# A change to a kernel

A Trainium2 kernel in Tile for eight cores. Each change is traced through the code before it is run; then its result is given, and at the end why.

## The inputs

From the reference program:

~~~python
D_MODEL = 1024
BATCH = 1
SEQ = 1024
DEPTH = 1
D_PLE = 256
D_FF = 2816
MLSTM_HEADS = 4
MLSTM_HEAD_DIM = 128
MLSTM_WIDTH = MLSTM_HEADS * MLSTM_HEAD_DIM
GMLP_HEADS = 4
GMLP_HEAD_DIM = 128
GMLP_WIDTH = GMLP_HEADS * GMLP_HEAD_DIM
MIX_WIDTH = MLSTM_WIDTH + GMLP_WIDTH
CHUNK = 128
CONV_WIDTH = 4
N_NORMS = 8
EPS = 1e-6
IN_COLS = 4 * MLSTM_WIDTH + 2 * MLSTM_HEADS + 2 * GMLP_WIDTH
kernel_name = "hybrid_mlstm_gmlp_macaron_block"
_first_inputs = setup_float32
_narrow_inputs = setup_float32
~~~

The reference program's inputs, by name, type and shape, before any split over the cores:

~~~text
x: bfloat16 [1, 1024, 1024]
p: bfloat16 [1, 1, 1024, 256]
ffn1_gu: bfloat16 [1, 1024, 5632]
ffn1_down: bfloat16 [1, 2816, 1024]
ffn2_gu: bfloat16 [1, 1024, 5632]
ffn2_down: bfloat16 [1, 2816, 1024]
w_in: bfloat16 [1, 1024, 3080]
conv_w: bfloat16 [1, 4, 1024]
conv_b: bfloat16 [1, 1024]
b_if: bfloat16 [1, 8]
mh_norm_g: bfloat16 [1, 512]
gmlp_ln_g: bfloat16 [1, 512]
gmlp_ln_b: bfloat16 [1, 512]
w_spatial: bfloat16 [1, 4, 128, 128]
b_spatial: bfloat16 [1, 4, 128]
w_out: bfloat16 [1, 1024, 1024]
w_ple: bfloat16 [1, 256, 1024]
w_ple_gate: bfloat16 [1, 1024, 1024]
norm_g: bfloat16 [1, 8, 1024]
~~~

## The kernel

This version passes the check below. Parts that the changes do not touch are left out, as marked.

~~~python
import functools
import numpy as np
import ml_dtypes
import concourse.bass as bass
from concourse import mybir
from concourse.kernels.custom_comms.operand import DstId, remote_transfer
from concourse.libnrt import PhysicalAddress, get_dma_mask_from_physical, logical_to_physical_core_id
F32 = mybir.dt.float32
BF = mybir.dt.bfloat16
A = mybir.AluOpType
AF = mybir.ActivationFunctionType
P = 128
EPS = 1e-6
NEG = -1e30
HID = 1408
QK = 128.0 ** -0.5
HALVES = (slice(0, 512), slice(512, 1024))
def input_shard_spec():
    return {"p": (None, None, ("hbm", "core_a", "core_b"), None)}
@functools.cache
def _phys(parity):
    return [logical_to_physical_core_id(c, parity, trn_type="TRN2") for c in range(128)]
def _route(arm, rank):
    me = arm.logical
    ph = _phys(arm.node_id_4 & 1)
    to = ph[me - me % 8 + rank]
    mask = get_dma_mask_from_physical(ph[me], to)
    return DstId(rid=arm.pa.rid, pnc=PhysicalAddress.from_phys(to).pnc), mask
def _tables():
    i = np.arange(P)
    ident = np.eye(P)
    ones = np.ones((P, P))
    upper = (i[:, None] <= i[None, :]).astype(np.float64)
    last = np.zeros((P, P))
    last[P - 1] = 1.0
    f32 = np.concatenate([ident, ones, upper, last], 1).astype(np.float32)
    neg_ts = np.where(i[None, :] > i[:, None], NEG, 0.0)
    neg_st = np.where(i[:, None] > i[None, :], NEG, 0.0)
    bf = np.concatenate([ident, ones, neg_ts, neg_st], 1).astype(ml_dtypes.bfloat16)
    pair = np.arange(8)[:, None] // 2
    before = np.arange(4)[None, :] < pair
    core = np.concatenate([np.where(before, 0.0, NEG), before * 1.0, (pair == 0) * 1.0, (pair > 0) * 1.0], 1)
    return f32, bf, core.astype(np.float32)
def kernel(tc, ins, outs):
    nc = tc.nc
    f32_np, bf_np, core_np = _tables()
    t_f32 = nc.inline_tensor(f32_np, name="tab_f32")
    t_bf = nc.inline_tensor(bf_np, name="tab_bf")
    t_core = nc.inline_tensor(core_np, name="tab_core")
    out = outs[0]
    SYNC = mybir.DependencyInfo(mybir.DependencyClass.Sync, mybir.DependencyReason.DATA)
    with (
        tc.sbuf_pool(name="const", bufs=1) as cp,
        tc.sbuf_pool(name="wts", bufs=1) as wp,
        tc.sbuf_pool(name="act", bufs=1) as ap_,
        tc.sbuf_pool(name="rot", bufs=2) as rp,
        tc.sbuf_pool(name="one", bufs=1) as r1,
        tc.psum_pool(name="ps", bufs=4) as pp,
    ):
        stream = [0]
        def psum(shape, dt=F32):
            return pp.tile(shape, dt, name="bank", tag=f"bank{stream[0]}")
        def rot(shape, dt, name):
            return (rp if name in ("sg", "dg") else r1).tile(shape, dt, name=name, tag=f"{name}{stream[0]}")
        recv1 = [ap_.tile([P, 1024], BF, name=f"recv1_{t}") for t in range(2)]
        recv3 = [ap_.tile([P, 1024], BF, name=f"recv3_{t}") for t in range(2)]
        recv5 = ap_.tile([P, 1024], BF, name="recv5")
        halo_in = [ap_.tile([P, 8, 8, 3], BF, name=f"halo_in{t}") for t in range(2)]
        stat_in = [ap_.tile([P, 8, 6], F32, name=f"stat_in{t}") for t in range(2)]
        st_in = [ap_.tile([P, 8, 2, 129], BF, name=f"st_in{t}") for t in range(2)]
        shared = [*recv1, *recv3, recv5, *halo_in, *stat_in, *st_in]
        j_sp = nc.sync.partition_id()
        j_dv = nc.vector.partition_id()
        j_pe = nc.tensor.partition_id()
        pid_g = nc.gpsimd.partition_id()
        jj = j_sp % 2
        rows = cp.tile([P, P], BF, name="rows")
        nc.vector.memset(rows[:], 0.0)
        nc.scalar.dma_start(out=rows[0:64, :], in_=ins["norm_g"][0].rearrange("n (k c) -> (n k) c", c=P))
        cbf = cp.tile([P, 4 * P], BF, name="cbf")
        nc.scalar.dma_start(out=cbf[:], in_=t_bf[:, :])
        ident = cbf[:, 0:P]
        ones_bf = cbf[:, P:2 * P]
        neg_ts = cbf[:, 2 * P:3 * P]
        neg_st = cbf[:, 3 * P:4 * P]
        loads = []
        def load(dst, src, limit=0):
            ins_ = nc.sync.dma_start(out=dst, in_=src)
            if limit and len(loads) >= limit:
                tc.add_manual_dep(ins_.ins, loads[-limit].ins.name, SYNC, reason="few loads in flight")
            loads.append(ins_)
        CH = [(c * 256, 256 if c < 5 else 128) for c in range(6)]
        def load_gu(gu, c, limit=0):
            gv = gu[0].rearrange("(k p) n -> p k n", p=P)
            o, w = CH[c]
            wt = wp.tile([P, 8, 2, w], BF, name=f"gu{c}")
            for s in range(2):
                load(wt[:, :, s, :], gv[:, :, bass.ds(jj * HID + (s * 2816 + o), w)], limit)
            return wt
        def load_dn(down, c, limit=0):
            kk = 2 if c < 5 else 1
            wt = wp.tile([P, kk, 1024], BF, name=f"dn{c}")
            load(wt[:], down[0, bass.ds(jj * HID + c * 256, kk * P), :].rearrange("(k p) n -> p k n", p=P), limit)
            return wt
        x_sb = [ap_.tile([P, 1024], BF, name=f"x{t}") for t in range(2)]
        def load_x(t):
            load(x_sb[t][:], ins["x"][0, bass.ds((j_sp // 2) * P + t * 512, P), :])
        load_x(0)
        w1 = [load_gu(ins["ffn1_gu"], 0)]
        load_x(1)
        w1.append(load_gu(ins["ffn1_gu"], 1))
        cf = cp.tile([P, 4 * P], F32, name="cf")
        identf, onesf, upperf, lastf = (cf[:, i * P:(i + 1) * P] for i in range(4))
        corem = cp.tile([P, 10], F32, name="corem")
        bif = cp.tile([P, 2, 2], BF, name="bif")
        lnb_bc = cp.tile([P, 256], BF, name="lnb_bc")
        bsp = cp.tile([1, 2, P], BF, name="bsp")
        cbr = cp.tile([1, 2, 256], BF, name="cbr")
        wsp = cp.tile([P, 2, P], BF, name="wsp")
        p_sb = cp.tile([P, 256], BF, name="p_sb")
        gbc = {n: cp.tile([P, 1024], BF, name=f"gbc{n}", tag=f"gbc{n % 4}") for n in (1, 3, 5, 7)}
        w1 += [load_gu(ins["ffn1_gu"], c) for c in (2, 3)]
        load(gbc[1][:], ins["norm_g"][:, 1, :].partition_broadcast(P))
        w1 += [load_gu(ins["ffn1_gu"], c) for c in (4, 5)]
        cwv = ins["conv_w"][0].rearrange("t (s f) -> t s f", s=2)
        for s in range(2):
            for m in range(2):
                r0 = 64 + (s * 2 + m) * 4
                load(rows[r0:r0 + 4, :], cwv[:, s, bass.ds(jj * 256 + m * P, P)])
        for n, r0 in (("mh_norm_g", 80), ("gmlp_ln_g", 82)):
            load(rows[r0:r0 + 2, :], ins[n][:, bass.ds(jj * 256, 256)].rearrange("o (m c) -> (o m) c", m=2))
        load(cf[:], t_f32[:, :])
        d1 = [load_dn(ins["ffn1_down"], c) for c in range(6)]
        load(corem[:], t_core[bass.ds(j_sp, 1), :].partition_broadcast(P))
        load(bif[:], ins["b_if"].rearrange("o (g h) -> o g h", g=2)[:, :, bass.ds(jj * 2, 2)].partition_broadcast(P))
        wi = ins["w_in"][0].rearrange("(k p) n -> p k n", p=P)
        w_if = wp.tile([P, 8, 2, 2], BF, name="w_if")
        for s in range(2):
            load(w_if[:, :, s, :], wi[:, :, bass.ds(jj * 2 + (2048 + 4 * s), 2)], 3)
        w_qk = wp.tile([P, 8, 512], BF, name="wa")
        w_ou = wp.tile([P, 8, 512], BF, name="wb")
        w_vv = wp.tile([P, 8, 512], BF, name="wc")
        for wt, offs in ((w_vv, (1024, 2568)), (w_qk, (0, 512)), (w_ou, (1536, 2056))):
            for s in range(2):
                load(wt[:, :, s * 256:(s + 1) * 256], wi[:, :, bass.ds(jj * 256 + offs[s], 256)], 3)
        load(cbr[:], ins["conv_b"].rearrange("o (s f) -> o s f", s=2)[:, :, bass.ds(jj * 256, 256)], 3)
        load(lnb_bc[:], ins["gmlp_ln_b"][:, bass.ds(jj * 256, 256)].partition_broadcast(P), 3)
        load(bsp[:], ins["b_spatial"][:, bass.ds(jj * 2, 2), :], 3)
        load(wsp[:], ins["w_spatial"][0].rearrange("g t s -> t g s")[:, bass.ds(jj * 2, 2), :], 3)
        w_o = wp.tile([P, 4, 1024], BF, name="w_o")
        for s in range(2):
            load(w_o[:, s * 2:(s + 1) * 2, :], ins["w_out"][0, bass.ds(jj * 256 + s * 512, 256), :].rearrange("(k p) n -> p k n", p=P), 2)
        load(gbc[3][:], ins["norm_g"][:, 3, :].partition_broadcast(P), 2)
        w2 = [load_gu(ins["ffn2_gu"], c, 2) for c in range(6)]
        d2 = [load_dn(ins["ffn2_down"], c, 2) for c in range(6)]
        load(p_sb[:], ins["p"][0, 0], 2)
        for n in (5, 7):
            load(gbc[n][:], ins["norm_g"][:, n, :].partition_broadcast(P), 2)
        w_pl = wp.tile([P, 2, 1024], BF, name="w_pl", tag="wc")
        load(w_pl[:], ins["w_ple"][0].rearrange("(k p) n -> p k n", p=P), 2)
        gview = ins["w_ple_gate"][0].rearrange("(k p) n -> p k n", p=P)
        w_pg = []
        for h in range(2):
            wt = wp.tile([P, 8, 512], BF, name=("wa", "wb")[h])
            load(wt[:], gview[:, :, h * 512:(h + 1) * 512], 2)
            w_pg.append(wt)
        neghalf = cp.tile([P, 4], F32, name="neghalf")
        nc.vector.memset(neghalf[:], -0.5)
        euler = cp.tile([P, 16], F32, name="euler")
        nc.vector.memset(euler[:], float(np.e))
        one4 = cp.tile([P, 4], F32, name="one4")
        nc.vector.memset(one4[:], 1.0)
        ident32 = cp.tile([P, P], BF, name="ident32")
        nc.vector.tensor_scalar(ident32[:], ident, 32.0, None, A.mult)
        def rsqrt_into(r, s):
            nc.gpsimd.tensor_tensor(r, s, neghalf[:, 0:r.shape[-1]], A.pow)
        def exp_small(r, s, n):
            nc.gpsimd.tensor_tensor(r, euler[:, 0:n], s, A.pow)
        def halves_rstd(ss, tag):
            tmp = rot([P, 1], F32, f"tmp_{tag}")
            nc.vector.tensor_scalar(tmp[:], ss[:, 0:1], ss[:, 1:2], 1024 * EPS, A.add, A.add)
            r = rot([P, 1], F32, f"r_{tag}")
            rsqrt_into(r[:], tmp[:])
            return r
        def sumsq(src, tag):
            ss = rot([P, 2], F32, f"ss_{tag}")
            for h, sl in enumerate(HALVES):
                junk = rot([P, 512], BF, "junk")
                nc.scalar.activation(junk[:], src[:, sl], AF.Square, accum_out=ss[:, h:h + 1])
            return ss
        def norm_T(h_sb, gcol, dst, tag):
            r = halves_rstd(sumsq(h_sb, tag), tag)
            dg = rot([P, P], BF, "dg")
            nc.vector.tensor_scalar(dg[:], ident32[:], r[:], None, A.mult)
            for q in range(2):
                ps = psum([P, 4, P])
                for k in range(4):
                    kk = q * 4 + k
                    nc.tensor.matmul(ps[:, k, :], lhsT=h_sb[:, kk * P:(kk + 1) * P], rhs=dg[:], start=True, stop=True)
                gs = gcol[:, q * 4:(q + 1) * 4].unsqueeze(2).broadcast_to([P, 4, P])
                nc.vector.tensor_tensor(dst[:, q * 4:(q + 1) * 4, :], ps[:], gs, A.mult)
        gT_ps = psum([P, 64], BF)
        nc.tensor.transpose(gT_ps[:], rows[0:64, :], ident[0:64, 0:64])
        cols_g = cp.tile([P, 64], F32, name="cols_g")
        nc.vector.tensor_copy(cols_g[:], gT_ps[:])
        def gcol(n):
            return cols_g[:, n * 8:(n + 1) * 8]
        hT1, hT2 = (ap_.tile([P, 11, 2 * P], BF, name=f"hT{i}", tag="hT") for i in (1, 2))
        def gu_unit(xT, ws, m0, dst):
            n = 2 if m0 < 10 else 1
            wt = ws[m0 // 2]
            ps = psum([P, 2, n, P])
            for s in range(2):
                for mi in range(n):
                    for k in range(8):
                        nc.tensor.matmul(ps[:, s, mi, :], lhsT=wt[:, k, s, mi * P:(mi + 1) * P], rhs=xT(k), start=(k == 0), stop=(k == 7))
            sg = rot([P, 2, P], F32, "sg")
            nc.scalar.activation(sg[:, 0:n, :], ps[:, 0], AF.Sigmoid)
            nc.vector.tensor_tensor(sg[:, 0:n, :], sg[:, 0:n, :], ps[:, 0], A.mult)
            nc.vector.tensor_tensor(dst, sg[:, 0:n, :], ps[:, 1], A.mult)
        def rows_matmul(lhs, rhs, nk, h):
            ps = psum([P, 512])
            for k in range(nk):
                nc.tensor.matmul(ps[:], lhsT=lhs(k), rhs=rhs(k, h), start=(k == 0), stop=(k == nk - 1))
            return ps
        def dn_rhs(ds):
            return lambda k, h: ds[k // 2][:, k % 2, HALVES[h]]
        with tc.collective(replica_groups=[list(range(8))], shared_outs=[s[:] for s in shared], sems=18) as cc:
            sems = list(cc.sems)
            def pair_send(dst, src):
                sem = sems.pop(0)
                for arm in tc.SwitchCoreId([mybir.EngineType.Pool], n=256):
                    to, mask = _route(arm, arm.logical % 8 ^ 1)
                    cc.remote_dma_fused([remote_transfer(dst_ids=[to], dma_engine_mask=mask, remote_sem=sem.sem, src=src, dst=dst)])
                cc.wait_inc(sem, 16, acquire=[dst], expected_ns=900)
            def broadcast(dst, src, dims):
                sem = sems.pop(0)
                inc = cc.remote_dma_broadcast_einops(dst, src, remote_sem=sem, repeat=f"R p {dims} -> S p R {dims}")
                cc.wait_inc(sem, inc, acquire=[dst])
            def post(y, resid, g, h_out, tag):
                r = halves_rstd(sumsq(y, tag), tag)
                for sl in HALVES:
                    nc.vector.scalar_tensor_tensor(y[:, sl], y[:, sl], r[:], gbc[g][:, sl], A.mult, A.mult)
                    nc.vector.tensor_tensor(h_out[:, sl], y[:, sl], resid(sl), A.add)
            def allreduce_post(lhs, rhs, nk, recv, resid, g, gnext, h_out, xT, tag):
                snd = rot([P, 1024], BF, "snd")
                y = rot([P, 1024], BF, "y")
                for h, sl in enumerate(HALVES):
                    ps = rows_matmul(lhs, rhs, nk, h)
                    nc.scalar.activation(snd[:, sl], ps[:], AF.Copy)
                    pair_send(recv[:, sl], snd[:, sl])
                    nc.vector.tensor_tensor(y[:, sl], ps[:], recv[:, sl], A.add)
                post(y, resid, g, h_out, tag)
                norm_T(h_out, gcol(gnext), xT, tag + "n")
            h1 = [ap_.tile([P, 1024], BF, name=f"h1_{t}") for t in range(2)]
            h2 = ap_.tile([P, 2, 1024], BF, name="h2")
            aT, xnT, fT = ([ap_.tile([P, 8, 3 + P], BF, name=f"{n}{t}", tag=f"T{t}") for t in range(2)] for n in ("aT", "xnT", "fT"))
# ... lines 258 to 262 left out
            def mixer_constants():
                rT_ps = psum([P, 20], BF)
                nc.tensor.transpose(rT_ps[:], rows[64:84, :], ident[64:84, 64:84])
                cols = cp.tile([P, 20], F32, name="cols")
                nc.vector.tensor_copy(cols[:], rT_ps[:])
                cdiag = cp.tile([P, 4, 4, P], BF, name="cdiag")
                for c in range(16):
                    nc.vector.tensor_scalar(cdiag[:, c // 4, c % 4, :], ident, cols[:, c:c + 1], None, A.mult)
                wsT = cp.tile([P, 2, P], BF, name="wsT")
                ws_ps = psum([P, 2, P], BF)
                for g in range(2):
                    nc.tensor.transpose(ws_ps[:, g, :], wsp[:, g, :], ident)
                nc.vector.tensor_tensor(wsT[:], ws_ps[:], upperf.unsqueeze(1).broadcast_to([P, 2, P]), A.mult)
                Bc = cp.tile([P, 2, P], F32, name="Bc")
                bc_ps = psum([P, 2, P])
                for g in range(2):
                    nc.tensor.matmul(bc_ps[:, g, :], lhsT=lnb_bc[:, g * P:(g + 1) * P], rhs=wsT[:, g, :], start=True, stop=False)
                    nc.tensor.matmul(bc_ps[:, g, :], lhsT=ones_bf[0:1, :], rhs=bsp[:, g, :], start=False, stop=True)
                nc.vector.tensor_copy(Bc[:], bc_ps[:])
                nc.vector.tensor_scalar(gbc[3][:], gbc[3][:], 32.0, None, A.mult)
                cst.update(cdiag=cdiag, mhg=cols[:, 16:18], lng=cols[:, 18:20], wsT=wsT, Bc=Bc)
            def mixer(t):
                def tile_(shape, name, dt=F32):
                    return ap_.tile(shape, dt, name=f"{name}{t}")
# ... lines 287 to 289 left out
                broadcast(halo_in[t][:], hal[:], "k f")
                psg = psum([P, 4])
                for k in range(8):
                    nc.tensor.matmul(psg[:], lhsT=a[:, k, :], rhs=w_if[:, k].rearrange("p a b -> p (a b)"), start=(k == 0), stop=(k == 7))
                gates = tile_([P, 2, 2], "gates")
                nc.vector.tensor_tensor(gates[:], psg[:].rearrange("p (a b) -> p a b", a=2), bif[:], A.add)
                li, fx = gates[:, 0, :], gates[:, 1, :]
                lf = tile_([P, 2], "lf")
                ga = tile_([P, 2], "ga")
                nc.vector.scalar_tensor_tensor(ga[:], fx, -1.0, fx, A.mult, A.max)
                nc.scalar.activation(ga[:], ga[:], AF.Exp, scale=-1.0)
                nc.scalar.activation(ga[:], ga[:], AF.Ln, bias=1.0)
                nc.vector.scalar_tensor_tensor(lf[:], fx, 0.0, ga[:], A.min, A.subtract)
                psb = psum([P, 2, 2])
                nc.tensor.matmul(psb[:, 0, :], lhsT=upperf, rhs=lf[:], start=True, stop=True)
                nc.tensor.matmul(psb[:, 1, :], lhsT=onesf, rhs=lf[:], start=True, stop=True)
                stat = tile_([P, 6], "stat")
                b_ = tile_([P, 2], "b_")
                gg = tile_([P, 2], "gg")
                nc.vector.tensor_copy(b_[:], psb[:, 0, :])
                nc.vector.tensor_copy(stat[:, 2:4], psb[:, 1, :])
                nc.vector.tensor_tensor(gg[:], li, b_[:], A.subtract)
                dgg = rot([P, 2, P], F32, "dgg")
                for h in range(2):
                    nc.vector.tensor_scalar(dgg[:, h, :], identf, gg[:, h:h + 1], None, A.mult)
                psG = psum([P, 2, P])
                nc.tensor.matmul(psG[:].rearrange("p a b -> p (a b)"), lhsT=onesf, rhs=dgg[:].rearrange("p a b -> p (a b)"), start=True, stop=False)
                for h in range(2):
                    nc.tensor.matmul(psG[:, h, :], lhsT=ident, rhs=neg_ts, start=False, stop=(h == 1))
                Ml = tile_([P, 2], "Ml")
                nc.vector.tensor_reduce(Ml[:], psG[:], mybir.AxisListType.X, A.max)
                dgm = rot([P, 2, P], F32, "dgg")
                for h in range(2):
                    nc.vector.tensor_scalar(dgm[:, h, :], identf, Ml[:, h:h + 1], -1.0, A.mult, A.mult)
                psE = psum([P, 2, P])
                nc.tensor.matmul(psE[:].rearrange("p a b -> p (a b)"), lhsT=onesf, rhs=dgm[:].rearrange("p a b -> p (a b)"), start=True, stop=False)
                for h in range(2):
                    nc.tensor.matmul(psE[:, h, :], lhsT=ident, rhs=neg_st, start=False, stop=(h == 1))
                psm = psum([P, 2])
                nc.tensor.matmul(psm[:], lhsT=lastf, rhs=Ml[:], start=True, stop=True)
                nc.vector.tensor_copy(stat[:, 0:2], psm[:])
                ET = tile_([P, 2, P], "ET")
                for h in range(2):
                    nc.scalar.activation(ET[:, h, :], psE[:, h, :], AF.Exp, bias=gg[:, h:h + 1])
                psv = rows_matmul(lambda k: a[:, k, :], lambda k, h: w_vv[:, k, :], 8, 0)
                vt = tile_([P, 2, 130], "vt", BF)
                nc.vector.memset(vt[:, :, 128:129], 1.0)
                nc.vector.tensor_copy(vt[:, :, 0:128], psv[:, 0:256].rearrange("p (h e) -> p h e", h=2))
                vgf = tile_([P, 256], "vgf")
                nc.scalar.activation(vgf[:], psv[:, 256:512], AF.Erf, scale=0.5 ** 0.5)
                nc.vector.scalar_tensor_tensor(vgf[:], vgf[:], 1.0, psv[:, 256:512], A.add, A.mult)
                nc.vector.tensor_scalar(vgf[:], vgf[:], 0.5, None, A.mult)
                bst = tile_([P, 6], "bst")
# ... lines 343 to 347 left out
                else:
                    hsel = tile_([P, 8, 3], "hsel", BF)
                    nc.vector.tensor_scalar(hsel[:], halo_in[0][:, bass.ds(prev, 1)].squeeze(1), corem[:, 8:9], None, A.mult)
                    nc.vector.scalar_tensor_tensor(aT[1][:, :, 0:3], halo_in[1][:, bass.ds(prev, 1)].squeeze(1), corem[:, 9:10], hsel[:], A.mult, A.add)
                raw = tile_([P, 4, 3 + P], "raw", BF)
                for s in (1, 0):
                    psq = psum([P, 2, 3 + P])
                    for m in range(2):
                        for k in range(8):
                            nc.tensor.matmul(psq[:, m, :], lhsT=w_qk[:, k, (s * 2 + m) * P:(s * 2 + m + 1) * P], rhs=aT[t][:, k, :], start=(k == 0), stop=(k == 7))
                    nc.vector.tensor_copy(raw[:, s * 2:s * 2 + 2, :], psq[:])
                qkT = tile_([P, 4, P], "qkT", BF)
                for s in (1, 0):
                    psc = psum([P, 2, P])
                    for m in range(2):
                        for tap in range(4):
                            nc.tensor.matmul(psc[:, m, :], lhsT=cst["cdiag"][:, s * 2 + m, tap, :], rhs=raw[:, s * 2 + m, tap:tap + P], start=(tap == 0), stop=False)
                        nc.tensor.matmul(psc[:, m, :], lhsT=cbr[:, s, m * P:(m + 1) * P], rhs=ones_bf[0:1, :], start=False, stop=True)
                    sq = rot([P, 2, P], F32, "sg")
                    nc.scalar.activation(sq[:], psc[:], AF.Sigmoid)
                    nc.vector.tensor_tensor(qkT[:, s * 2:s * 2 + 2, :], sq[:], psc[:], A.mult)
                psk = psum([P, 2, P], BF)
                ke = tile_([P, 2, P], "ke", BF)
                psa = psum([P, 2, 129])
                for h in range(2):
                    nc.tensor.transpose(psk[:, h, :], qkT[:, 2 + h, :], ident)
                for h in range(2):
                    nc.vector.tensor_scalar(ke[:, h, :], psk[:, h, :], ET[:, h, 127:128], QK, A.mult, A.mult)
                    nc.tensor.matmul(psa[:, h, :], lhsT=ke[:, h, :], rhs=vt[:, h, 0:129], start=True, stop=True)
                st_out = tile_([P, 2, 129], "st_out", BF)
                nc.vector.tensor_copy(st_out[:], psa[:])
                broadcast(st_in[t][:], st_out[:], "h f")
                psS = psum([P, 2, P])
                for h in range(2):
                    nc.tensor.matmul(psS[:, h, :], lhsT=qkT[:, 2 + h, :], rhs=qkT[:, h, :], start=True, stop=True)
                PT = tile_([P, 2, P], "PT", BF)
                nc.vector.scalar_tensor_tensor(PT[:], psS[:], QK, ET[:], A.mult, A.mult)
                psI = psum([P, 2, 129])
                for h in range(2):
                    nc.tensor.matmul(psI[:, h, :], lhsT=PT[:, h, :], rhs=vt[:, h, 0:129], start=True, stop=True)
                sv = stat_in[t][:].rearrange("p (q w) f -> p w f q", w=2)
                st = tile_([P, 4, 4], "st")
                nc.vector.tensor_copy(st[:], sv[:, bass.ds(par, 1), 0:4, :].squeeze(1))
                pre = tile_([P, 2, 4], "pre")
                for h in range(2):
# ... lines 393 to 418 left out
                nc.vector.tensor_tensor(sm[:], st[:, 2:4, :], indm, A.mult)
                nc.vector.tensor_reduce(Pp[:], sm[:], mybir.AxisListType.X, A.add)
                if t == 1:
                    nc.vector.tensor_tensor(Pp[:], Pp[:], cst["tot"][:], A.add)
                mi = tile_([P, 2], "mi")
                nc.vector.tensor_tensor(mi[:], U2[:], Pp[:], A.add)
                Mt = tile_([P, 2], "Mt")
                nc.vector.tensor_tensor(Mt[:], mi[:], Ml[:], A.max)
                fx_ = tile_([P, 6], "fx")
                nc.vector.tensor_tensor(fx_[:, 0:2], mi[:], Mt[:], A.subtract)
                nc.vector.tensor_tensor(fx_[:, 2:4], Ml[:], Mt[:], A.subtract)
                nc.vector.scalar_tensor_tensor(fx_[:, 4:6], b_[:], -1.0, Mt[:], A.mult, A.subtract)
                fac = tile_([P, 6], "fac")
                exp_small(fac[:], fx_[:], 6)
                tmpI = tile_([P, 2, 129], "tmpI")
                for h in range(2):
                    nc.scalar.activation(tmpI[:, h, :], psI[:, h, :], AF.Copy, scale=fac[:, 2 + h:3 + h])
                pso = psum([P, 4, P])
                for m in range(4):
                    for k in range(8):
# ... lines 439 to 463 left out
                sb = st_in[t][:].rearrange("p (q w) h f -> p q w h f", w=2)
                def combine(dst, weights, q_end, seed=None):
                    for h in range(2):
                        for q in range(q_end):
                            src = sb[:, q, bass.ds(par, 1), h, :].squeeze(1)
                            w = weights[:, h, q:q + 1]
                            last = dst[:, h, :]
                            if q == 0 and seed is None:
                                nc.vector.tensor_scalar(last, src, w, None, A.mult)
                            else:
                                nc.vector.scalar_tensor_tensor(last, src, w, last if q else seed[:, h, :], A.mult, A.add)
# ... lines 475 to 509 left out
                if t == 0:
                    UA = tile_([P, 2], "UA")
# ... lines 512 to 517 left out
                    CA = tile_([P, 2, 129], "CA")
# ... lines 519 to 521 left out
            def ffn1(t):
                norm_T(x_sb[t], gcol(0), xnT[t][:, :, 3:3 + P], f"n0{t}")
                for m0, n in units:
                    gu_unit(lambda k: xnT[t][:, k, 3:3 + P], w1, m0, hT1[:, m0:m0 + n, t * P:(t + 1) * P])
            def after_ffn1(t):
                allreduce_post(lambda k: hT1[:, k, t * P:(t + 1) * P], dn_rhs(d1), 11, recv1[t], lambda sl: x_sb[t][:, sl], 1, 2, h1[t], aT[t][:, :, 3:3 + P], f"f1{t}")
            def after_mixer(t, mixT):
                allreduce_post(lambda k: mixT[:, k, :], lambda k, h: w_o[:, k, HALVES[h]], 4, recv3[t], lambda sl: h1[t][:, sl], 3, 4, h2[:, t], fT[t][:, :, 3:3 + P], f"mx{t}")
            stream[0] = 0
            ffn1(0)
            nc.vector.tensor_scalar(gbc[1][:], gbc[1][:], 16.0, None, A.mult)
            after_ffn1(0)
            mixer_constants()
            mixT = mixer(0)
            after_mixer(0, mixT)
            stream[0] = 1
            ffn1(1)
            after_ffn1(1)
            mixT = mixer(1)
            after_mixer(1, mixT)
            for t in range(2):
                stream[0] = t
                for m0, n in units:
                    gu_unit(lambda k: fT[t][:, k, 3:3 + P], w2, m0, hT2[:, m0:m0 + n, t * P:(t + 1) * P])
            for n, sc in ((5, 16.0), (7, 32.0)):
                nc.vector.tensor_scalar(gbc[n][:], gbc[n][:], sc, None, A.mult)
            pT = cp.tile([P, 2, P], BF, name="pT")
            p_ps = psum([P, 2, P], BF)
            for k in range(2):
                nc.tensor.transpose(p_ps[:, k, :], p_sb[:, k * P:(k + 1) * P], ident)
            nc.vector.tensor_copy(pT[:], p_ps[:])
            stream[0] = 0
            jt = j_pe % 2
            off_o, off_m = (1 - jt) * P, jt * P
            snd5 = rot([P, 1024], BF, "snd")
            for h, sl in enumerate(HALVES):
                ps = rows_matmul(lambda k: hT2[:, k, bass.ds(off_o, P)], dn_rhs(d2), 11, h)
                nc.scalar.activation(snd5[:, sl], ps[:], AF.Copy)
                pair_send(recv5[:, sl], snd5[:, sl])
            y5 = rot([P, 1024], BF, "y")
            for h, sl in enumerate(HALVES):
                ps = rows_matmul(lambda k: hT2[:, k, bass.ds(off_m, P)], dn_rhs(d2), 11, h)
                nc.vector.tensor_tensor(y5[:, sl], ps[:], recv5[:, sl], A.add)
            h3 = ap_.tile([P, 1024], BF, name="h3", tag="x0")
            post(y5, lambda sl: h2[:, bass.ds(par, 1), sl].squeeze(1), 5, h3, "f2")
            eT = ap_.tile([P, 8, P], BF, name="eT", tag="T0")
            norm_T(h3, gcol(6), eT, "f2n")
            pw = ap_.tile([P, 1024], BF, name="pw", tag="x1")
            for h, sl in enumerate(HALVES):
                ps = rows_matmul(lambda k: pT[:, k, :], lambda k, h: w_pl[:, k, HALVES[h]], 2, h)
                nc.vector.tensor_copy(pw[:, sl], ps[:])
            y7 = rot([P, 1024], BF, "y")
            for h, sl in enumerate(HALVES):
                ps = rows_matmul(lambda k: eT[:, k, :], lambda k, h: w_pg[h][:, k, :], 8, h)
                th = rot([P, 512], BF, "junk")
                nc.scalar.activation(th[:], ps[:], AF.Sigmoid)
                nc.vector.tensor_tensor(y7[:, sl], th[:], pw[:, sl], A.mult)
            fin = rot([P, 1024], BF, "snd")
            post(y7, lambda sl: h3[:, sl], 7, fin, "pl")
        every = [wp.tile([P, 8, 512], BF, name=f"every{h}", tag=f"gu{h}") for h in range(2)]
# ... lines 582 to 586 left out
        for h, sl in enumerate(HALVES):
# ... lines 588 to 590 left out
~~~

## The check

Each version is built for the chip and then run in the instruction-level simulator with its race detector on. The run must end, and the outputs must be finite and agree with the reference within bounds. A version can fail by a data race, a semaphore race, a deadlock, NaN or inf, wrong values, a read of memory that it has not written, or a refusal by the build. The simulator fills memory that was never written with NaN and refuses most reads of bytes that still belong to an earlier tile. Tile gives a tile its slot at its first write; tiles of one tag take their slots in the order in which the code first writes them, while other ready work may be reordered; a deadlock over slots is found when the kernel is built.

## Change 1, to the kernel above

~~~diff
--- before.py
+++ after.py
@@ -31,12 +31,9 @@
     ident = np.eye(P)
     ones = np.ones((P, P))
     upper = (i[:, None] <= i[None, :]).astype(np.float64)
-    last = np.zeros((P, P))
-    last[P - 1] = 1.0
-    f32 = np.concatenate([ident, ones, upper, last], 1).astype(np.float32)
+    f32 = np.concatenate([ident, ones, upper], 1).astype(np.float32)
     neg_ts = np.where(i[None, :] > i[:, None], NEG, 0.0)
-    neg_st = np.where(i[:, None] > i[None, :], NEG, 0.0)
-    bf = np.concatenate([ident, ones, neg_ts, neg_st], 1).astype(ml_dtypes.bfloat16)
+    bf = np.concatenate([ident, ones, neg_ts], 1).astype(ml_dtypes.bfloat16)
     pair = np.arange(8)[:, None] // 2
     before = np.arange(4)[None, :] < pair
     core = np.concatenate([np.where(before, 0.0, NEG), before * 1.0, (pair == 0) * 1.0, (pair > 0) * 1.0], 1)
@@ -55,11 +52,11 @@
         tc.sbuf_pool(name="act", bufs=1) as ap_,
         tc.sbuf_pool(name="rot", bufs=2) as rp,
         tc.sbuf_pool(name="one", bufs=1) as r1,
-        tc.psum_pool(name="ps", bufs=4) as pp,
+        tc.psum_pool(name="ps", bufs=1) as pp,
     ):
-        stream = [0]
+        stream = [2]
         def psum(shape, dt=F32):
-            return pp.tile(shape, dt, name="bank", tag=f"bank{stream[0]}")
+            return pp.tile(shape, dt, name="bank", tag=f"bank{stream[0]}", bufs=(4, 3, 1)[stream[0]])
         def rot(shape, dt, name):
             return (rp if name in ("sg", "dg") else r1).tile(shape, dt, name=name, tag=f"{name}{stream[0]}")
         recv1 = [ap_.tile([P, 1024], BF, name=f"recv1_{t}") for t in range(2)]
@@ -77,12 +74,11 @@
         rows = cp.tile([P, P], BF, name="rows")
         nc.vector.memset(rows[:], 0.0)
         nc.scalar.dma_start(out=rows[0:64, :], in_=ins["norm_g"][0].rearrange("n (k c) -> (n k) c", c=P))
-        cbf = cp.tile([P, 4 * P], BF, name="cbf")
+        cbf = cp.tile([P, 3 * P], BF, name="cbf")
         nc.scalar.dma_start(out=cbf[:], in_=t_bf[:, :])
         ident = cbf[:, 0:P]
         ones_bf = cbf[:, P:2 * P]
         neg_ts = cbf[:, 2 * P:3 * P]
-        neg_st = cbf[:, 3 * P:4 * P]
         loads = []
         def load(dst, src, limit=0):
             ins_ = nc.sync.dma_start(out=dst, in_=src)
@@ -95,7 +91,8 @@
             o, w = CH[c]
             wt = wp.tile([P, 8, 2, w], BF, name=f"gu{c}")
             for s in range(2):
-                load(wt[:, :, s, :], gv[:, :, bass.ds(jj * HID + (s * 2816 + o), w)], limit)
+                for ks in (slice(0, 4), slice(4, 8)) if limit else (slice(0, 8),):
+                    load(wt[:, ks, s, :], gv[:, ks, bass.ds(jj * HID + (s * 2816 + o), w)], limit)
             return wt
         def load_dn(down, c, limit=0):
             kk = 2 if c < 5 else 1
@@ -109,8 +106,8 @@
         w1 = [load_gu(ins["ffn1_gu"], 0)]
         load_x(1)
         w1.append(load_gu(ins["ffn1_gu"], 1))
-        cf = cp.tile([P, 4 * P], F32, name="cf")
-        identf, onesf, upperf, lastf = (cf[:, i * P:(i + 1) * P] for i in range(4))
+        cf = cp.tile([P, 3 * P], F32, name="cf")
+        identf, onesf, upperf = (cf[:, i * P:(i + 1) * P] for i in range(3))
         corem = cp.tile([P, 10], F32, name="corem")
         bif = cp.tile([P, 2, 2], BF, name="bif")
         lnb_bc = cp.tile([P, 256], BF, name="lnb_bc")
@@ -119,37 +116,38 @@
         wsp = cp.tile([P, 2, P], BF, name="wsp")
         p_sb = cp.tile([P, 256], BF, name="p_sb")
         gbc = {n: cp.tile([P, 1024], BF, name=f"gbc{n}", tag=f"gbc{n % 4}") for n in (1, 3, 5, 7)}
-        w1 += [load_gu(ins["ffn1_gu"], c) for c in (2, 3)]
+        w1 += [load_gu(ins["ffn1_gu"], c) for c in range(2, 6)]
+        d1 = [load_dn(ins["ffn1_down"], c) for c in range(4)]
         load(gbc[1][:], ins["norm_g"][:, 1, :].partition_broadcast(P))
-        w1 += [load_gu(ins["ffn1_gu"], c) for c in (4, 5)]
+        d1 += [load_dn(ins["ffn1_down"], c) for c in (4, 5)]
         cwv = ins["conv_w"][0].rearrange("t (s f) -> t s f", s=2)
         for s in range(2):
             for m in range(2):
                 r0 = 64 + (s * 2 + m) * 4
-                load(rows[r0:r0 + 4, :], cwv[:, s, bass.ds(jj * 256 + m * P, P)])
+                load(rows[r0:r0 + 4, :], cwv[:, s, bass.ds(jj * 256 + m * P, P)], 4)
         for n, r0 in (("mh_norm_g", 80), ("gmlp_ln_g", 82)):
-            load(rows[r0:r0 + 2, :], ins[n][:, bass.ds(jj * 256, 256)].rearrange("o (m c) -> (o m) c", m=2))
-        load(cf[:], t_f32[:, :])
-        d1 = [load_dn(ins["ffn1_down"], c) for c in range(6)]
-        load(corem[:], t_core[bass.ds(j_sp, 1), :].partition_broadcast(P))
-        load(bif[:], ins["b_if"].rearrange("o (g h) -> o g h", g=2)[:, :, bass.ds(jj * 2, 2)].partition_broadcast(P))
+            load(rows[r0:r0 + 2, :], ins[n][:, bass.ds(jj * 256, 256)].rearrange("o (m c) -> (o m) c", m=2), 4)
         wi = ins["w_in"][0].rearrange("(k p) n -> p k n", p=P)
         w_if = wp.tile([P, 8, 2, 2], BF, name="w_if")
         for s in range(2):
-            load(w_if[:, :, s, :], wi[:, :, bass.ds(jj * 2 + (2048 + 4 * s), 2)], 3)
+            load(w_if[:, :, s, :], wi[:, :, bass.ds(jj * 2 + (2048 + 4 * s), 2)], 4)
+        load(bif[:], ins["b_if"].rearrange("o (g h) -> o g h", g=2)[:, :, bass.ds(jj * 2, 2)].partition_broadcast(P), 4)
+        load(corem[:], t_core[bass.ds(j_sp, 1), :].partition_broadcast(P), 4)
+        load(cf[:], t_f32[:, :], 3)
         w_qk = wp.tile([P, 8, 512], BF, name="wa")
         w_ou = wp.tile([P, 8, 512], BF, name="wb")
         w_vv = wp.tile([P, 8, 512], BF, name="wc")
-        for wt, offs in ((w_vv, (1024, 2568)), (w_qk, (0, 512)), (w_ou, (1536, 2056))):
+        for wt, offs in ((w_vv, (1024, 2568)), (w_qk, (512, 0)), (w_ou, (1536, 2056))):
             for s in range(2):
-                load(wt[:, :, s * 256:(s + 1) * 256], wi[:, :, bass.ds(jj * 256 + offs[s], 256)], 3)
+                for q in range(2):
+                    load(wt[:, 4 * q:4 * q + 4, s * 256:(s + 1) * 256], wi[:, 4 * q:4 * q + 4, bass.ds(jj * 256 + offs[s], 256)], 3)
         load(cbr[:], ins["conv_b"].rearrange("o (s f) -> o s f", s=2)[:, :, bass.ds(jj * 256, 256)], 3)
         load(lnb_bc[:], ins["gmlp_ln_b"][:, bass.ds(jj * 256, 256)].partition_broadcast(P), 3)
         load(bsp[:], ins["b_spatial"][:, bass.ds(jj * 2, 2), :], 3)
         load(wsp[:], ins["w_spatial"][0].rearrange("g t s -> t g s")[:, bass.ds(jj * 2, 2), :], 3)
         w_o = wp.tile([P, 4, 1024], BF, name="w_o")
-        for s in range(2):
-            load(w_o[:, s * 2:(s + 1) * 2, :], ins["w_out"][0, bass.ds(jj * 256 + s * 512, 256), :].rearrange("(k p) n -> p k n", p=P), 2)
+        for s in range(4):
+            load(w_o[:, s, :], ins["w_out"][0, bass.ds(jj * 256 + (s // 2 * 512 + s % 2 * P), P), :], 2)
         load(gbc[3][:], ins["norm_g"][:, 3, :].partition_broadcast(P), 2)
         w2 = [load_gu(ins["ffn2_gu"], c, 2) for c in range(6)]
         d2 = [load_dn(ins["ffn2_down"], c, 2) for c in range(6)]
@@ -177,11 +175,10 @@
         def exp_small(r, s, n):
             nc.gpsimd.tensor_tensor(r, euler[:, 0:n], s, A.pow)
         def halves_rstd(ss, tag):
-            tmp = rot([P, 1], F32, f"tmp_{tag}")
-            nc.vector.tensor_scalar(tmp[:], ss[:, 0:1], ss[:, 1:2], 1024 * EPS, A.add, A.add)
-            r = rot([P, 1], F32, f"r_{tag}")
-            rsqrt_into(r[:], tmp[:])
-            return r
+            r = rot([P, 2], F32, f"r_{tag}")
+            nc.vector.tensor_scalar(r[:, 0:1], ss[:, 0:1], 1024 * EPS, None, A.add)
+            nc.gpsimd.tensor_scalar(r[:, 1:2], ss[:, 1:2], r[:, 0:1], -0.5, A.add, A.pow)
+            return r[:, 1:2]
         def sumsq(src, tag):
             ss = rot([P, 2], F32, f"ss_{tag}")
             for h, sl in enumerate(HALVES):
@@ -191,7 +188,7 @@
         def norm_T(h_sb, gcol, dst, tag):
             r = halves_rstd(sumsq(h_sb, tag), tag)
             dg = rot([P, P], BF, "dg")
-            nc.vector.tensor_scalar(dg[:], ident32[:], r[:], None, A.mult)
+            nc.vector.tensor_scalar(dg[:], ident32[:], r, None, A.mult)
             for q in range(2):
                 ps = psum([P, 4, P])
                 for k in range(4):
@@ -240,7 +237,7 @@
             def post(y, resid, g, h_out, tag):
                 r = halves_rstd(sumsq(y, tag), tag)
                 for sl in HALVES:
-                    nc.vector.scalar_tensor_tensor(y[:, sl], y[:, sl], r[:], gbc[g][:, sl], A.mult, A.mult)
+                    nc.vector.scalar_tensor_tensor(y[:, sl], y[:, sl], r, gbc[g][:, sl], A.mult, A.mult)
                     nc.vector.tensor_tensor(h_out[:, sl], y[:, sl], resid(sl), A.add)
             def allreduce_post(lhs, rhs, nk, recv, resid, g, gnext, h_out, xT, tag):
                 snd = rot([P, 1024], BF, "snd")
@@ -294,43 +291,35 @@
                 gates = tile_([P, 2, 2], "gates")
                 nc.vector.tensor_tensor(gates[:], psg[:].rearrange("p (a b) -> p a b", a=2), bif[:], A.add)
                 li, fx = gates[:, 0, :], gates[:, 1, :]
-                lf = tile_([P, 2], "lf")
-                ga = tile_([P, 2], "ga")
-                nc.vector.scalar_tensor_tensor(ga[:], fx, -1.0, fx, A.mult, A.max)
-                nc.scalar.activation(ga[:], ga[:], AF.Exp, scale=-1.0)
-                nc.scalar.activation(ga[:], ga[:], AF.Ln, bias=1.0)
-                nc.vector.scalar_tensor_tensor(lf[:], fx, 0.0, ga[:], A.min, A.subtract)
+                nlf = tile_([P, 2], "nlf")
+                nc.scalar.activation(nlf[:], fx, AF.Softplus, scale=-1.0)
+                rg = rot([P, 2, P], F32, "dgg")
+                psG = psum([P, 2, P])
+                for h in range(2):
+                    nc.vector.tensor_scalar(rg[:, h, :], upperf, nlf[:, h:h + 1], None, A.mult)
+                    nc.vector.scalar_tensor_tensor(rg[:, h, :], identf, li[:, h:h + 1], rg[:, h, :], A.mult, A.add)
+                nc.tensor.matmul(psG[:].rearrange("p a b -> p (a b)"), lhsT=onesf, rhs=rg[:].rearrange("p a b -> p (a b)"), start=True, stop=True)
                 psb = psum([P, 2, 2])
-                nc.tensor.matmul(psb[:, 0, :], lhsT=upperf, rhs=lf[:], start=True, stop=True)
-                nc.tensor.matmul(psb[:, 1, :], lhsT=onesf, rhs=lf[:], start=True, stop=True)
+                nc.tensor.matmul(psb[:, 0, :], lhsT=upperf, rhs=nlf[:], start=True, stop=True)
+                nc.tensor.matmul(psb[:, 1, :], lhsT=onesf, rhs=nlf[:], start=True, stop=True)
                 stat = tile_([P, 6], "stat")
-                b_ = tile_([P, 2], "b_")
+                nb_ = tile_([P, 2], "nb_")
                 gg = tile_([P, 2], "gg")
-                nc.vector.tensor_copy(b_[:], psb[:, 0, :])
-                nc.vector.tensor_copy(stat[:, 2:4], psb[:, 1, :])
-                nc.vector.tensor_tensor(gg[:], li, b_[:], A.subtract)
-                dgg = rot([P, 2, P], F32, "dgg")
-                for h in range(2):
-                    nc.vector.tensor_scalar(dgg[:, h, :], identf, gg[:, h:h + 1], None, A.mult)
-                psG = psum([P, 2, P])
-                nc.tensor.matmul(psG[:].rearrange("p a b -> p (a b)"), lhsT=onesf, rhs=dgg[:].rearrange("p a b -> p (a b)"), start=True, stop=False)
-                for h in range(2):
-                    nc.tensor.matmul(psG[:, h, :], lhsT=ident, rhs=neg_ts, start=False, stop=(h == 1))
-                Ml = tile_([P, 2], "Ml")
-                nc.vector.tensor_reduce(Ml[:], psG[:], mybir.AxisListType.X, A.max)
-                dgm = rot([P, 2, P], F32, "dgg")
-                for h in range(2):
-                    nc.vector.tensor_scalar(dgm[:, h, :], identf, Ml[:, h:h + 1], -1.0, A.mult, A.mult)
-                psE = psum([P, 2, P])
-                nc.tensor.matmul(psE[:].rearrange("p a b -> p (a b)"), lhsT=onesf, rhs=dgm[:].rearrange("p a b -> p (a b)"), start=True, stop=False)
-                for h in range(2):
-                    nc.tensor.matmul(psE[:, h, :], lhsT=ident, rhs=neg_st, start=False, stop=(h == 1))
-                psm = psum([P, 2])
-                nc.tensor.matmul(psm[:], lhsT=lastf, rhs=Ml[:], start=True, stop=True)
-                nc.vector.tensor_copy(stat[:, 0:2], psm[:])
+                nc.vector.tensor_copy(nb_[:], psb[:, 0, :])
+                nc.vector.tensor_scalar(stat[:, 2:4], psb[:, 1, :], -1.0, None, A.mult)
+                nc.vector.tensor_tensor(gg[:], li, nb_[:], A.add)
+                nc.vector.tensor_reduce(stat[:, 0:2], psG[:], mybir.AxisListType.X, A.max)
+                kw = tile_([P, 2], "kw")
+                nc.vector.tensor_tensor(kw[:], gg[:], stat[:, 0:2], A.subtract)
+                exp_small(kw[:], kw[:], 2)
+                gm = rot([P, 2, P], F32, "dgg2")
+                nc.vector.tensor_tensor(gm[:], psG[:], neg_ts.unsqueeze(1).broadcast_to([P, 2, P]), A.add)
+                Ml = tile_([P, 4], "Ml")
+                nc.vector.tensor_reduce(Ml[:, 0:2], gm[:], mybir.AxisListType.X, A.max)
+                nc.vector.tensor_scalar(Ml[:, 2:4], Ml[:, 0:2], -1.0, None, A.mult)
                 ET = tile_([P, 2, P], "ET")
                 for h in range(2):
-                    nc.scalar.activation(ET[:, h, :], psE[:, h, :], AF.Exp, bias=gg[:, h:h + 1])
+                    nc.scalar.activation(ET[:, h, :], gm[:, h, :], AF.Exp, bias=Ml[:, 2 + h:3 + h])
                 psv = rows_matmul(lambda k: a[:, k, :], lambda k, h: w_vv[:, k, :], 8, 0)
                 vt = tile_([P, 2, 130], "vt", BF)
                 nc.vector.memset(vt[:, :, 128:129], 1.0)
@@ -354,7 +343,7 @@
                     psq = psum([P, 2, 3 + P])
                     for m in range(2):
                         for k in range(8):
-                            nc.tensor.matmul(psq[:, m, :], lhsT=w_qk[:, k, (s * 2 + m) * P:(s * 2 + m + 1) * P], rhs=aT[t][:, k, :], start=(k == 0), stop=(k == 7))
+                            nc.tensor.matmul(psq[:, m, :], lhsT=w_qk[:, k, ((1 - s) * 2 + m) * P:((1 - s) * 2 + m + 1) * P], rhs=aT[t][:, k, :], start=(k == 0), stop=(k == 7))
                     nc.vector.tensor_copy(raw[:, s * 2:s * 2 + 2, :], psq[:])
                 qkT = tile_([P, 4, P], "qkT", BF)
                 for s in (1, 0):
@@ -372,16 +361,21 @@
                 for h in range(2):
                     nc.tensor.transpose(psk[:, h, :], qkT[:, 2 + h, :], ident)
                 for h in range(2):
-                    nc.vector.tensor_scalar(ke[:, h, :], psk[:, h, :], ET[:, h, 127:128], QK, A.mult, A.mult)
+                    nc.vector.tensor_scalar(ke[:, h, :], psk[:, h, :], kw[:, h:h + 1], QK, A.mult, A.mult)
                     nc.tensor.matmul(psa[:, h, :], lhsT=ke[:, h, :], rhs=vt[:, h, 0:129], start=True, stop=True)
                 st_out = tile_([P, 2, 129], "st_out", BF)
                 nc.vector.tensor_copy(st_out[:], psa[:])
                 broadcast(st_in[t][:], st_out[:], "h f")
                 psS = psum([P, 2, P])
                 for h in range(2):
-                    nc.tensor.matmul(psS[:, h, :], lhsT=qkT[:, 2 + h, :], rhs=qkT[:, h, :], start=True, stop=True)
+                    nc.tensor.matmul(psS[:, h, :], lhsT=qkT[:, h, :], rhs=qkT[:, 2 + h, :], start=True, stop=True)
+                Pts = tile_([P, 2, P], "Pts", BF)
+                nc.vector.scalar_tensor_tensor(Pts[:], psS[:], QK, ET[:], A.mult, A.mult)
+                psP = psum([P, 2, P], BF)
                 PT = tile_([P, 2, P], "PT", BF)
-                nc.vector.scalar_tensor_tensor(PT[:], psS[:], QK, ET[:], A.mult, A.mult)
+                for h in range(2):
+                    nc.tensor.transpose(psP[:, h, :], Pts[:, h, :], ident)
+                nc.scalar.activation(PT[:], psP[:], AF.Copy)
                 psI = psum([P, 2, 129])
                 for h in range(2):
                     nc.tensor.matmul(psI[:, h, :], lhsT=PT[:, h, :], rhs=vt[:, h, 0:129], start=True, stop=True)
@@ -423,11 +417,11 @@
                 mi = tile_([P, 2], "mi")
                 nc.vector.tensor_tensor(mi[:], U2[:], Pp[:], A.add)
                 Mt = tile_([P, 2], "Mt")
-                nc.vector.tensor_tensor(Mt[:], mi[:], Ml[:], A.max)
+                nc.vector.tensor_tensor(Mt[:], mi[:], Ml[:, 0:2], A.max)
                 fx_ = tile_([P, 6], "fx")
                 nc.vector.tensor_tensor(fx_[:, 0:2], mi[:], Mt[:], A.subtract)
-                nc.vector.tensor_tensor(fx_[:, 2:4], Ml[:], Mt[:], A.subtract)
-                nc.vector.scalar_tensor_tensor(fx_[:, 4:6], b_[:], -1.0, Mt[:], A.mult, A.subtract)
+                nc.vector.tensor_tensor(fx_[:, 2:4], Ml[:, 0:2], Mt[:], A.subtract)
+                nc.vector.tensor_tensor(fx_[:, 4:6], nb_[:], Mt[:], A.subtract)
                 fac = tile_([P, 6], "fac")
                 exp_small(fac[:], fx_[:], 6)
                 tmpI = tile_([P, 2, 129], "tmpI")
@@ -527,11 +521,11 @@
                 allreduce_post(lambda k: hT1[:, k, t * P:(t + 1) * P], dn_rhs(d1), 11, recv1[t], lambda sl: x_sb[t][:, sl], 1, 2, h1[t], aT[t][:, :, 3:3 + P], f"f1{t}")
             def after_mixer(t, mixT):
                 allreduce_post(lambda k: mixT[:, k, :], lambda k, h: w_o[:, k, HALVES[h]], 4, recv3[t], lambda sl: h1[t][:, sl], 3, 4, h2[:, t], fT[t][:, :, 3:3 + P], f"mx{t}")
+            mixer_constants()
             stream[0] = 0
             ffn1(0)
             nc.vector.tensor_scalar(gbc[1][:], gbc[1][:], 16.0, None, A.mult)
             after_ffn1(0)
-            mixer_constants()
             mixT = mixer(0)
             after_mixer(0, mixT)
             stream[0] = 1
@@ -543,6 +537,7 @@
                 stream[0] = t
                 for m0, n in units:
                     gu_unit(lambda k: fT[t][:, k, 3:3 + P], w2, m0, hT2[:, m0:m0 + n, t * P:(t + 1) * P])
+            stream[0] = 2
             for n, sc in ((5, 16.0), (7, 32.0)):
                 nc.vector.tensor_scalar(gbc[n][:], gbc[n][:], sc, None, A.mult)
             pT = cp.tile([P, 2, P], BF, name="pT")
@@ -550,6 +545,10 @@
             for k in range(2):
                 nc.tensor.transpose(p_ps[:, k, :], p_sb[:, k * P:(k + 1) * P], ident)
             nc.vector.tensor_copy(pT[:], p_ps[:])
+            pw = ap_.tile([P, 1024], BF, name="pw", tag="x1")
+            for h, sl in enumerate(HALVES):
+                ps = rows_matmul(lambda k: pT[:, k, :], lambda k, h: w_pl[:, k, HALVES[h]], 2, h)
+                nc.vector.tensor_copy(pw[:, sl], ps[:])
             stream[0] = 0
             jt = j_pe % 2
             off_o, off_m = (1 - jt) * P, jt * P
@@ -566,10 +565,6 @@
             post(y5, lambda sl: h2[:, bass.ds(par, 1), sl].squeeze(1), 5, h3, "f2")
             eT = ap_.tile([P, 8, P], BF, name="eT", tag="T0")
             norm_T(h3, gcol(6), eT, "f2n")
-            pw = ap_.tile([P, 1024], BF, name="pw", tag="x1")
-            for h, sl in enumerate(HALVES):
-                ps = rows_matmul(lambda k: pT[:, k, :], lambda k, h: w_pl[:, k, HALVES[h]], 2, h)
-                nc.vector.tensor_copy(pw[:, sl], ps[:])
             y7 = rot([P, 1024], BF, "y")
             for h, sl in enumerate(HALVES):
                 ps = rows_matmul(lambda k: eT[:, k, :], lambda k, h: w_pg[h][:, k, :], 8, h)
~~~

### Trace

1. The hunks, in order.
 - `_tables`: drops `last` and `neg_st`. `f32` becomes [128, 384], `bf` [128, 384].
 - PSUM pool: `bufs=1`, with per-tag counts `(4, 3, 1)` for `bank0`, `bank1`, `bank2`. `stream` starts at 2.
 - `cbf`, `cf`: three blocks each; `neg_st` and `lastf` go.
 - `load_gu`: halves along k when `limit` is set.
 - Load order: `d1` earlier, `cf`/`corem`/`bif` later, limits of 4 and 3; `w_qk` offsets swapped; `w_vv`, `w_qk`, `w_ou` split by k; `w_o` in four row blocks.
 - `halves_rstd`: one [P, 2] tile, GpSimd `tensor_scalar`, returns an AP. `norm_T` and `post` drop `r[:]`.
 - Gates: Softplus, `nlf`, `rg`, `psG` as one matmul, `nb_`, `kw`, `gm`, `Ml` [P, 4], `ET` transposed.
 - `psq` index; `ke` scale; `psS` operands swapped, `Pts`, `psP`, `PT`.
 - `Mt`, `fx_`: `Ml[:, 0:2]` and `nb_`.
 - `mixer_constants()` before `ffn1(0)`; `pw` before `snd5`; stream 2 around both.

2. Tables. `identf, onesf, upperf` are columns 0:128, 128:256 and 256:384 of a 384-wide array, matching `cf` [P, 3P]. `ident`, `ones_bf` and `neg_ts` keep their columns in `cbf` [P, 3P]. The printed readers of `lastf` and `neg_st` were `psm` and `psE`, both removed. Omitted lines may hold readers and are not judged.

3. PSUM count. The slots are 4 + 3 + 1 = 8, one bank each, because no tile exceeds 2 KiB: `ps` [P, 4, P] F32 is 2048 bytes, and `psq` is 2·131·4 = 1048. The Trainium skill's PSUM page gives eight 2 KiB banks per partition. Eight fit exactly.

4. Can the single `bank2` slot deadlock? The first writes go `gT_ps`, `rT_ps`, `ws_ps`, `bc_ps`, then `p_ps` and two `ps` tiles. `gT_ps` is last read by `tensor_copy(cols_g[:], gT_ps[:])`, before `rT_ps` is written. `rT_ps` ends at the `cols` copy. `ws_ps` ends at the `wsT` multiply, and `bc_ps` needs `wsT`, which is made from `ws_ps`, not held open by it. `p_ps` ends at the copy to `pT`, and each half of `pw` is copied before the next. Only one is ever needed at a time.

5. Three slots of `bank1`. In `ffn1(1)` each `gu_unit` holds one and `norm_T` drains each. In `allreduce_post`, half 0 holds one until its add with `recv`, which needs only `snd`. In the mixer, `psG` and `psb` overlap but are drained by `nb_`, `stat`, the max and `gm`. `psv` drains into `vt` and `vgf`. `psk` and `psa` overlap: two. `psS` drains to `Pts` before `psP`, `psP` drains to `PT` before `psI`. `psI` lasts until `tmpI`, and `pso` is written after that. The printed lines need at most two or so. PSUM tiles in the omitted lines cannot be counted.

6. Does moving `mixer_constants` ahead of `ffn1(0)` form a cycle? It reads `cbf`, `rows[64:84]`, `wsp`, `lnb_bc`, `bsp`, `cf` and `gbc[3]`. All those loads stand ahead of `w2 = ...`, the first loads that reuse slots (`gu0`..). `wa`, `wb`, `wc` and `w_o` are first uses. A limit makes a load wait only for earlier loads. So even if PE and VectorE stood at the constants, SP would still reach `gbc[3]` without `ffn1`. This costs time at worst.

7. `pw` earlier. It takes tag `x1`, whose earlier tile `x_sb[1]` has its last read in `post` of `after_ffn1(1)`, already in program order. `w_pl` waits behind `gbc[5]` (needs `gbc[1]` released after `post` f11). Its own slot `wc` needs `w_vv` finished in `mixer(1)`. All these precede `pw`. No cycle appears.

8. Load addressing. `w_qk` half 0 now holds offset 512 (k), half 1 offset 0 (q). At s=1, `(1 - s) * 2 + m` gives columns 0..255, that is k; at s=0 columns 256..511, that is q. `raw` keeps its layout. For `w_o`, s=0,1,2,3 gives row offsets 0, 128, 512, 640, as the old two loads with k=0,1 did. The k halves 0:4 and 4:8 cover eight in `load_gu` and in the `w_in` loads. `for ks in (..) if limit else (slice(0, 8),)` parses as one conditional. Early `limit` of 4 and 3 find far more entries in `loads`.

9. `halves_rstd`. VectorE writes `r[:, 0:1] = ss0 + 1024*EPS`; GpSimd computes `(ss1 + r0) ** -0.5` into `r[:, 1:2]`. All operands are in SBUF, which GpSimd may access. The columns are distinct and Tile tracks the read after write. `pow` already ran on GpSimd, though with `tensor_tensor`; the Trainium skill does not say whether the scalar form is refused. This stays a small build risk. The result equals the old one. The printed callers pass `r` as an AP.

10. Gate algebra. `nlf` = softplus(-fx) = -logsigmoid(fx), equal to minus the old `lf`. The enum list shown in the skill is open-ended, so Softplus is neither confirmed nor denied there. `rg[p, s] = upper[p, s]·nlf[p] + ident[p, s]·li[p]`, and ones summed over p give cumsum(nlf)[s] + li[s] = li - b = gg on every row. The in-place second write reads the same elements it writes. `psb` gives nb and the negative total; the latter is multiplied by -1 into `stat[:, 2:4]`, so the sign returns. `stat[:, 0:2]` is the max over all 128 columns, which is the old `Ml` at row 127.

11. Mask and exponent. `gm[t, h, s] = gg[s] + neg_ts[t, s]`, with NEG where s > t, one PSUM input and one SBUF input. `Ml[:, 0:2]` is its row maximum, never masked since s = t is always open. `ET[t, h, s] = exp(gm - Ml)`; masked entries go to exp(-1e30) = 0, as before. `Ml[:, 2:4]` is written before use as bias. Finite everywhere.

12. `kw`. The old weight was `ET[s, 127]` = exp(gg[s] - Ml[127]). The new one is e^(gg - stat0), the same value. In-place `exp_small(kw[:], kw[:], 2)` reads each element before writing it; the exponent is at most about 0, so no overflow.

13. Could the transposed score be the wrong way round? `psS` has lhsT = q and rhs = k, giving [t, s], matching `ET`. The BF transpose gives `psP` [s, t], then `PT` as lhsT yields [t, f]. `psP` is BF, unit step and even count, the form in which the PSUM page says every element lands at its own address. Both transposes overwrite, so flags do not matter. The layout agrees.

14. Factors and space. `fx_[:, 4:6] = nb - Mt` equals -b - Mt. Printed `b_` readers are renamed. New tiles are `dgg2` 2·1024 and `Pts` 2·512 plus small ones, less 768 for tables and the `tmp_` tiles. Growth is about 2 KiB, and the total cannot be formed with mixer tiles omitted.

15. Weighing. No printed line leads to a failure. What remains is Softplus or GpSimd `pow` being refused, a hidden fourth `bank1` tile, or a hidden use of a dropped name. The riskiest new access is the transposed `ET`/`psS` pair, closed by `nc.tensor.transpose(psP[:, h, :], Pts[:, h, :], ident)`. The forecast is a pass.

Verdict before the run: it passes the check (chance of passing: 80 in 100).

### Result

The version was refused by the build.

~~~text
AssertionError: tensor_scalar on nc.gpsimd: op0=add and op1=pow must each be one of bypass, add, subtract, mult, max, min, is_equal, is_gt, is_ge, is_le, is_lt, the Pool engine's TENSOR_SCALAR op set (neuron-cc: NCC_IXCG966 "Instruction engine check failed (Pool)"; a bit-vector op pair is a Vector-engine-only form there, NCC_IBIR766). not_equal and the bit-vector ops run on nc.vector.tensor_scalar; divide, pow, mod and abs_max on neither engine's tensor_scalar
~~~

## Trying a fix

Step 9 raised this risk: the message's `op0=add and op1=pow` are the GpSimd `tensor_scalar` in `halves_rstd`, and `pow` is outside the listed set. VectorE's `tensor_scalar` lacks it too, so the repair forms the sum there and takes the power with `rsqrt_into`, whose `tensor_tensor` passed before.

~~~diff
--- before.py
+++ after.py
@@ -177,6 +177,6 @@
         def halves_rstd(ss, tag):
             r = rot([P, 2], F32, f"r_{tag}")
-            nc.vector.tensor_scalar(r[:, 0:1], ss[:, 0:1], 1024 * EPS, None, A.add)
-            nc.gpsimd.tensor_scalar(r[:, 1:2], ss[:, 1:2], r[:, 0:1], -0.5, A.add, A.pow)
+            nc.vector.tensor_scalar(r[:, 0:1], ss[:, 0:1], ss[:, 1:2], 1024 * EPS, A.add, A.add)
+            rsqrt_into(r[:, 1:2], r[:, 0:1])
             return r[:, 1:2]
         def sumsq(src, tag):
~~~

Both instructions have the forms of the passing kernel; the one [P, 2] tile and the returned `r[:, 1:2]` stay, and `neghalf[:, 0:1]` matches the width. The refusal came early in building, so later lines are untested: `AF.Softplus` may be refused or inexact, left-out lines may name a dropped tile, or `bank1` with three slots may deadlock. The printed lines show none of these, so a pass is likelier. Chance of passing: 70 in 100.

The patched version was refused by the build.

~~~text
ValueError: Not enough space for pool "one" with 14.8125 kb per partition, max_allocated=0 in MemoryType.SB. There was 14.4375 kb per partition left
Pool allocated at kernel.py:54
~~~

### A second try, on top of the first

The first cause held and its patch cured it: the op refusal is gone, and a space fault that it hid shows. Pool `one` needs 14.8125 kb with 14.4375 kb left, so 0.375 kb is missing. `snd`, `y` and `junk`, one slot per stream, take 4 + 4 + 2 kb. `dgg` takes 2 kb more, and 26 `ss_` and `r_` tiles, padded to 32 bytes, take 0.8125 kb. The other 2 kb are `gm = rot([P, 2, P], F32, "dgg2")`, the change's new tag and the line that breaks the budget. A repair must free at least 384 bytes. `rg` is last read by the `psG` matmul, and `gm` is made from `psG`, so `gm` can take the slot of `dgg`, as `dgm` did before. No data or step of the algorithm changes.

~~~diff
--- before.py
+++ after.py
@@ -313,5 +313,5 @@
                 nc.vector.tensor_tensor(kw[:], gg[:], stat[:, 0:2], A.subtract)
                 exp_small(kw[:], kw[:], 2)
-                gm = rot([P, 2, P], F32, "dgg2")
+                gm = rot([P, 2, P], F32, "dgg")
                 nc.vector.tensor_tensor(gm[:], psG[:], neg_ts.unsqueeze(1).broadcast_to([P, 2, P]), A.add)
                 Ml = tile_([P, 4], "Ml")
~~~

The pool falls to 12.8125 kb, leaving 1.625 kb. The first write of `gm` waits for the matmul that reads `rg`, which its own input `psG` needs anyway, so the shared slot adds no cycle. `ET` reads `gm` before any later `dgg` tile of the printed code. Still open are a slot deadlock in `bank1` or `bank2`, `AF.Softplus` and left-out readers; the printed order speaks for a pass. Chance of passing: 77 in 100.

The patched version passed the check.

The run confirms both cures in the simulator's check; the patched version was not run on a chip. The first patch gives up only the fused add and power. `gm` waits for nothing new, since `psG` already follows the read of `rg`. "the line that breaks the budget" is too strong: without the 1024 bytes of `Pts` the pool would also have fitted. No run tested the second hunk without the first.

## Why change 1 failed

The deciding rule comes from the message: an op pair must be legal in the instruction that carries it, whatever the same engine accepts elsewhere. Before the change, the power stood in `rsqrt_into` as a `tensor_tensor`. The second rule is of space: all tags of all SBUF pools that are open at the same time share one partition's budget. Before the change, `dgm` had reused a dead slot and `ET` needed no `Pts` beside it.

On a chip. The build refuses this version, so no program exists and nothing reaches a chip.

The trace in hindsight. Step 9 reached the right line and weighed it too lightly. It noted that "`pow` already ran on GpSimd, though with `tensor_tensor`" and then called the scalar form "a small build risk". The printed code shows a warning sign: both earlier powers use `tensor_tensor` against filled tiles, `neghalf` and `euler`, although the exponent in one and the base in the other are constants, the kind of value a scalar operand is meant to carry. That does not prove the rule, but it should have weighed more. Step 15 kept the risk in its list, but its sentence "No printed line leads to a failure" is false: the printed `nc.gpsimd.tensor_scalar` line is the one that the build refuses, and so the transposed `ET`/`psS` pair was not the riskiest part.

Step 14's "about 2 KiB" holds: `dgg2` is 2·1024 bytes and `Pts` 2·512, 3072 together, and the tables give back 768, which leaves 2304. The thirteen `tmp_` tiles, at 32 bytes each, give back 416 more, so the growth is 1888 bytes before other small tiles. The step left the space open because a total could not be formed, yet step 15 drops space from its list of what remains. An unknown total with known growth is a risk to list, and a new tag whose predecessor is already dead is the first place to save.

Step 5 is loose where it says that the add with `recv` "needs only `snd`": `recv` is filled by the send of the peer core that `arm.logical % 8 ^ 1` names, so the add waits for the peer's `snd`. This has no part in either refusal.

To carry over. When an edit fuses ops into a GpSimd `tensor_scalar`, check `op0` and `op1` against that instruction's own op set: pow in a Pool `tensor_tensor` does not make it legal there. Filled constant tiles such as `neghalf` can be a sign that the scalar form was not available. When an edit adds a tag, count its bytes in every stream and look for a dead slot that is at least as large.
